# A change to a kernel

A Trainium2 kernel in raw Bass. Each change is traced through the code before it is run; then its result is given, and at the end why.

## The inputs

From the reference program:

~~~python
D_MODEL = 1024
BATCH = 1
SEQ = 512
DEPTH = 1
CHUNK = 64
POOL_WIDTH = D_MODEL // 2
POOL_GROUPS = 4
POOL_GROUP_DIM = POOL_WIDTH // POOL_GROUPS
POOL_WINDOWS = (2, 4, 8, 16)
CONV_WIDTH = D_MODEL // 2
CONV_K = 31
D_FF = 4 * D_MODEL
IN_COLS = POOL_WIDTH + 2 * CONV_WIDTH + 2 * D_MODEL
EPS = 1e-6
DEPTH_2 = 2
N_A_LAYERS = DEPTH_2 // 2
N_B_LAYERS = DEPTH_2 - N_A_LAYERS
A_HEADS = 8
A_DK = 128
A_DV = 128
A_CONV = 4
A_CHUNK = 64
A_QK = A_HEADS * A_DK
A_V = A_HEADS * A_DV
A_IN = 2 * A_QK + 2 * A_V + 2 * A_HEADS
B_HEADS = 16
B_KV_HEADS = 4
B_GROUP = B_HEADS // B_KV_HEADS
B_DH = 64
B_WINDOW = 128
B_BLOCK = 128
FFN_DIM = 2816
FFN_CONV = 3
_drawn_inputs = setup_inputs
def setup_inputs(seed=0):
    out = dict(first_inputs(seed))
    for name, value in second_inputs(seed + 1).items():
        if name != "x":
            out[name + "_2"] = value
    return out
def setup_inputs(seed=0):
    import zlib
    import numpy as np
    out = dict(_drawn_inputs(seed))
    spreads = {}
    factors = {'conv_ln_b': 5.376,
     'a_onorm_2': 3.128,
     'kv_norm_2': 4.917,
     'kv_b_2': 5.575,
     'b_norm_2': 8.0,
     'b_b_q_2': 8.0,
     'b_b_o_2': 14.699,
     'f_conv_b_2': 4.492,
     'b_sinks_2': 8.0}
    for name, (base, spread) in spreads.items():
        noise = np.random.default_rng([zlib.crc32(name.encode()), seed]).standard_normal(out[name].shape)
        drawn = base * np.exp(spread * noise) if base else spread * noise
        out[name] = __import__('jax').numpy.asarray(drawn.astype(out[name].dtype))
    for name, factor in factors.items():
        out[name] = (out[name] * factor).astype(out[name].dtype)
    return out
~~~

## The kernel

This version passes the check below. Parts that the changes do not touch are left out, as marked.

~~~python
from contextlib import ExitStack
import numpy as np
import concourse.bass as bass
from concourse import mybir
from concourse.alu_op_type import AluOpType as ALU
ACT = mybir.ActivationFunctionType
F32 = mybir.dt.float32
F32R = mybir.dt.float32r
P = 128
T = 512
NCH = T // P
D = 1024
# ... lines 13 to 17 left out
HEADS = 8
SLOTS = 4
LEAD = 2
# ... lines 21 to 28 left out
U_MLP = U_WO + 8
U_DELTA = U_MLP + 64
U_AOUT = U_DELTA + 32
# ... lines 32 to 60 left out
def build(nc, io):
    with ExitStack() as ctx:
# ... lines 63 to 67 left out
        for tag, squared, split in (("n0", 8, 8), ("ln", 4, 4), ("post0", 8, 0), ("n1", 8, 8), ("post1", 8, 0),
# ... lines 69 to 76 left out
            so_far["hi"] += split
# ... lines 78 to 88 left out
        def S(name):
            name = shared(name)[0]
            if name not in sems:
                sems[name] = ctx.enter_context(nc.semaphore(name))
            return sems[name]
        X = sb("X", KT * T)
        pairA = (sb("A_hi", KT * T, F32R), sb("A_lo", KT * T, F32R))
        pairB = (sb("B_hi", KT * T, F32R), sb("B_lo", KT * T, F32R))
        Y = sb("Y", KT * T)
        raw = sb("w_raw", SLOTS * 1024)
        w_hi = sb("w_hi", SLOTS * 1024, F32R)
        w_lo = sb("w_lo", SLOTS * 1024, F32R)
        par = sb("par", NPAR)
        half = sb("half", 8 + 96 + 22 * 3 + 22)
        cst = sb("cst", NCONST)
        ones = sb("ones", P)
        mhalf = sb("mhalf", 2 * NCH)
        R = sb("R", T)
        SQ = sb("SQ", 2 * T)
        SS = sb("SS", T)
        tok = sb("tok", 64)
        NSCR = 10260
        scr = sb("scr", NSCR)
        small = sb("small", 48 + KT * 16)
        rowp, tailw = small[:, 0:48], small[:, 48:48 + KT * 16]
        pw = (sb("pw_hi", 512, F32R), sb("pw_lo", 512, F32R))
        ps = [ctx.enter_context(nc.psum_tensor(f"ps{b}", [P, 512], F32)) for b in range(8)]
        def par_col(name, k=0):
            c = _cols[name][0] + k
            return par[:, c:c + 1] if isinstance(c, int) else par[:, bass.ds(c, 1)]
        def tile(buf, m, n=1):
            return buf[:, m * T:(m + n) * T] if isinstance(m, int) else buf[:, bass.ds(m * T, n * T)]
        ident = cst[:, C_ID:C_ID + P]
        tri = cst[:, C_TRI:C_TRI + P]
        TW = (pw[0][:, 0:KT * 16], pw[1][:, 0:KT * 16])
        o = 0
        def carve(n):
            nonlocal o
            o += n
            assert o <= NSCR, (o, NSCR)
            return scr[:, o - n:o]
        SG = carve(16 * T)
        UPW = T + 16
        VATH = carve(2 * T)
        VA, TH = VATH[:, 0:T], VATH[:, T:2 * T]
        TG = carve(2 * T)
        UP = [X[:, 4 * T + 2 * UPW:4 * T + 3 * UPW], VATH[:, 0:UPW], SQ[:, 0:UPW], Y[:, 4 * (T + CONV_K - 1) + T:4 * (T + CONV_K - 1) + T + UPW]]
        pwraw = SG[:, 0:512]
        PO = [SG[:, (8 + g) * T:(9 + g) * T] for g in range(4)]
        VPW = T + CONV_K - 1
        VP = Y[:, 0:4 * VPW]
        CTMP = Y[:, 4 * VPW + T:4 * VPW + 3 * T]
        CV = X[:, 0:4 * T]
        PAB = [X[:, 4 * T:4 * T + UPW], X[:, 4 * T + UPW:4 * T + 2 * UPW]]
        HS = [tile(Y, m) for m in range(4)] + [tile(X, m) for m in range(4, 8)]
        MS = SG[:, 0:2 * T]
        assert 4 * VPW + 3 * T <= KT * T
        block = ctx.enter_context(nc.Block())
        CREDIT = {"o_lo": 1, "t_lo": 1, "d_o1": 4, "d_o2": 1}
        for s in range(SLOTS):
            CREDIT[f"unit_done{s}"] = 1
            CREDIT[f"evac{s}"] = 1
        for name in ("mlp_sq", "gate_th"):
            CREDIT[name] = 4
        def count(name, n):
            return n + CREDIT.get(name, 0) + shared(name)[1]
        def credit(eng, *names):
            for name in names:
                eng.sem_inc(S(name), CREDIT[name])
        def rnd(base, i):
            assert base % SLOTS == 0
            return base // SLOTS + i
        def split_hi(act, r, s):
            act.wait_ge(S(f"raw_in{s}"), 16 * (r + 1))
            act.wait_ge(S(f"unit_done{s}"), count(f"unit_done{s}", r))
            c = slice(s * 1024, (s + 1) * 1024)
            nc.scalar.activation(w_hi[:, c], raw[:, c], ACT.Copy).then_inc(S(f"w_hi{s}"), 1)
        def split_lo(dve, r, s):
            dve.wait_ge(S(f"w_hi{s}"), count(f"w_hi{s}", r + 1))
# ... lines 168 to 180 stand in the diff
            pe.wait_ge(S(f"w_hi{s}"), count(f"w_hi{s}", r + 1))
            pe.wait_ge(S(f"w_lo{s}"), count(f"w_lo{s}", r + 1))
            pe.wait_ge(S(f"evac{(s + 2) % SLOTS}"), count(f"evac{(s + 2) % SLOTS}", r + 1 if s >= 2 else r))
        def blocks(pe, bank, s, pair, first, n, at=0, wait=None):
            for k in range(n):
                if wait:
                    wait(k)
                c = slice(s * 1024 + (at + k) * P, s * 1024 + (at + k + 1) * P)
                hi, lo = tile(pair[0], first + k), tile(pair[1], first + k)
                pe.matmul(ps[bank][:], w_hi[:, c], hi, start=k == 0, stop=False)
                pe.matmul(ps[bank][:], w_hi[:, c], lo, start=False, stop=False)
                last = pe.matmul(ps[bank][:], w_lo[:, c], hi, start=False, stop=k == n - 1)
            return last
        def part_blocks(pe, bank, s, pair, first, end, total=KT, wait=None):
            for k in range(first, end):
                if wait:
                    wait(k)
                c = slice(s * 1024 + k * P, s * 1024 + (k + 1) * P)
                hi, lo = tile(pair[0], k), tile(pair[1], k)
                pe.matmul(ps[bank][:], w_hi[:, c], hi, start=k == 0, stop=False)
                pe.matmul(ps[bank][:], w_hi[:, c], lo, start=False, stop=False)
                last = pe.matmul(ps[bank][:], w_lo[:, c], hi, start=False, stop=k == total - 1)
            return last
        def two_units(pe, r, pair, wait, late, n=KT):
            for s in range(2):
                unit_wait(pe, r, s)
                part_blocks(pe, s, s, pair, 0, n - late, n, wait)
            for s in range(2):
                part_blocks(pe, s, s, pair, n - late, n, n, wait).then_inc(S(f"unit_done{s}"), 1)
        def open_bank(s, spare):
            return s if s < 2 else spare + s - 2
        def open_segment(pe, r, s, pair, first, end, wait, spare):
            if first == 0:
                pe.wait_ge(S(f"w_hi{s}"), count(f"w_hi{s}", r + 1))
                pe.wait_ge(S(f"w_lo{s}"), count(f"w_lo{s}", r + 1))
                if s < 2:
                    pe.wait_ge(S(f"evac{s + 2}"), count(f"evac{s + 2}", r))
            last = part_blocks(pe, open_bank(s, spare), s, pair, first, end, KT, wait)
            if end == KT:
                last.then_inc(S(f"unit_done{s}"), 1)
        def open_hi(pe, r, s, pair, k, spare):
            if k == 0:
                pe.wait_ge(S(f"w_hi{s}"), count(f"w_hi{s}", r + 1))
                pe.wait_ge(S(f"w_lo{s}"), count(f"w_lo{s}", r + 1))
                if s < 2:
                    pe.wait_ge(S(f"evac{s + 2}"), count(f"evac{s + 2}", r))
            c = slice(s * 1024 + k * P, s * 1024 + (k + 1) * P)
            out = ps[open_bank(s, spare)][:]
            pe.matmul(out, w_hi[:, c], tile(pair[0], k), start=k == 0, stop=False)
            pe.matmul(out, w_lo[:, c], tile(pair[0], k), start=False, stop=False)
        def open_lo(pe, s, pair, k, spare):
            c = slice(s * 1024 + k * P, s * 1024 + (k + 1) * P)
            last = pe.matmul(ps[open_bank(s, spare)][:], w_hi[:, c], tile(pair[1], k), start=False, stop=k == KT - 1)
            if k == KT - 1:
                last.then_inc(S(f"unit_done{s}"), 1)
        def open_row(pe, tag):
            pe.wait_ge(S(tag + "_rt"), count(tag + "_rt", 1))
            spread(pe, tok[:, NCH:2 * NCH], 3).then_inc(S(tag + "_row"), 1)
        def open_loaded(pe, r, pair, tag, spare):
            wait = pair_wait(tag)(pe)
            for q in range(4):
                for s in range(q):
                    open_segment(pe, r, s, pair, 2 * q, 2 * q + 2, wait, spare)
                if q < 3:
                    open_segment(pe, r, q, pair, 0, 2 * q + 2, wait, spare)
            token_sums(pe, tag, KT, 2)
            open_segment(pe, r, 3, pair, 0, KT - 2, wait, spare)
            pe.wait_ge(S("cst_in"), count("cst_in", 16))
            open_row(pe, tag)
            open_segment(pe, r, 3, pair, KT - 2, KT, wait, spare)
        def open_by_tile(pe, r, pair, tag, spare):
            wait = pair_wait(tag)(pe)
            for k in range(KT):
# ... lines 254 to 261 left out
        def open_late(pe, r, pair, tag, spare, late=2):
            wait = pair_wait(tag)(pe)
            for s in range(3):
# ... lines 265 to 267 left out
                elif s == 2:
# ... lines 269 to 273 left out
        def unit_after_opening(pe, r, s, pair):
            pe.wait_ge(S(f"w_hi{s}"), count(f"w_hi{s}", r + 1))
            pe.wait_ge(S(f"w_lo{s}"), count(f"w_lo{s}", r + 1))
# ... lines 277 to 295 left out
        def norm_lo(dve, tag, g, pair, m):
            dve.wait_ge(S(tag + "_hi"), count(tag + "_hi", m + 1))
            nc.vector.scalar_tensor_tensor(out=tile(pair[1], m), in0=tile(X, m), scalar=par_col(g, m),
                                           in1=tile(pair[0], m).bitcast(F32), op0=ALU.mult, op1=ALU.subtract)\
# ... lines 300 to 376 left out
        HC = HEADS * NCH
# ... lines 378 to 380 left out
        NEA = carve(HEADS)
# ... lines 382 to 385 left out
        gc_rows = nc.dram_tensor("gc_rows", (HEADS, T), F32, kind="Internal").ap()
# ... lines 387 to 437 left out
        def delta_pe(pe, h, more):
            at = head_count(h)
            r = rnd(U_DELTA, h + 1)
            def out_part(s, first, end):
                if first == 0:
                    pe.wait_ge(S(f"w_hi{s}"), count(f"w_hi{s}", rnd(U_AOUT, 0) + 1))
                    pe.wait_ge(S(f"w_lo{s}"), count(f"w_lo{s}", rnd(U_AOUT, 0) + 1))
# ... lines 445 to 448 left out
            def part(s, first, n):
                if not more:
# ... lines 451 to 458 left out
            def fill(l, second):
                n = 2 * l + 4 + second
                part(n // KT, n % KT, 1)
# ... lines 462 to 471 left out
            part(0, 0, 2)
            pe.wait_ge(S("zeros"), count("zeros", ZEROS))
            for i in range(2):
# ... lines 475 to 478 left out
                part(0, 2 + 2 * i, 2)
# ... lines 480 to 562 left out
            for c in range(NCH):
# ... lines 564 to 575 left out
                if more:
                    part(2, 2 + c, 1)
                elif c:
# ... lines 579 to 583 left out
            if more:
                part(2, 6, 2)
                token_major_kq(pe, head_count(h + 1))
                part(3, 0, 3)
# ... lines 588 to 594 left out
            if more:
                part(3, 3, 5)
# ... lines 597 to 600 left out
        def conv_c0(act, h, k):
            act.wait_ge(S(f"evac{k}"), count(f"evac{k}", rnd(U_DELTA, h) + 1))
            nc.scalar.activation(AC[k % 2], AU[k % 2][:, APAD:APAD + T], ACT.Copy,
                                 scale=half[:, bass.ds(8 + (k * 8 + h) * 4 + 3, 1)]).then_inc(S("d_c0"), 1)
        def conv_tanh(act, h, k):
# ... lines 606 to 608 left out
            else:
                act.wait_ge(S(f"evac{k}"), count(f"evac{k}", rnd(U_DELTA, h) + 1))
# ... lines 611 to 634 left out
        def delta_act(act, h, more):
            at = head_count(h)
            a = nc.scalar
            r = rnd(U_DELTA, h + 1)
# ... lines 639 to 651 left out
            if more:
# ... lines 653 to 656 left out
            for l in range(1, 6):
                for i in range(2):
# ... lines 659 to 662 left out
                    else:
                        for b in range(2):
                            half_ = slice(64 * b, 64 * b + 64)
                            a.activation(two(TTF[:, 2 * i * P:2 * (i + 1) * P])[half_, :, half_],
                                         two(ps[6 + i][:, 0:P])[half_], ACT.Copy).then_inc(S("d_ttc"), 1)
                if more:
                    if l == 1:
                        conv_c0(act, h + 1, 0)
                    elif l == 2:
                        act.wait_ge(S("d_la"), at("d_la", 5))
                        decay_start(act, h + 1)
                    elif l == 3:
                        ahead(act, split_hi, r, 2)
                    elif l == 4:
                        decay_end(act, h + 1)
                    else:
                        conv_c0(act, h + 1, 1)
                        conv_tanh(act, h + 1, 0)
            for i in range(2):
                act.wait_ge(S("d_pw"), at("d_pw", i + 1))
                a.activation(WT[:, 2 * i * P:2 * (i + 1) * P], ps[4 + i][:, 0:2 * P], ACT.Copy, scale=-1.0)\
                    .then_inc(S("d_wt"), 1)
            if more:
                ahead(act, split_hi, r, 3)
                conv_tanh(act, h + 1, 1)
            else:
                for k in range(2):
                    ahead(act, split_hi, rnd(U_AOUT, 0), k)
            token_squares(act, at, "d_osq", "d_po", 1, 6, SUMO, SQO)
            if more:
                conv_c0(act, h + 1, 2)
            act.wait_ge(S("d_orow"), at("d_orow", 1))
            token_scale(act, "d_o1", KG, 6, lambda c: TK[:, 28 + c:29 + c])
            if more:
                kq_squares(act, head_count(h + 1))
                conv_tanh(act, h + 1, 2)
            act.wait_ge(S("d_o2"), at("d_o2", 1))
            a.activation(tile(pairB[0], h), O2, ACT.Copy).then_inc(S("o_hi"), 1)
            if more:
                conv_act(act, h + 1, 3)
        def conv_dve(dve, h, k, step, bank=None):
            at = head_count(h)
            v = nc.vector
            if step == 0:
                evacuate(dve, rnd(U_DELTA, h), k, AU[k % 2][:, APAD:APAD + T], 1.0, R[:], bank=bank)
            elif step < 4:
                tap = 3 - step
                if step == 1:
                    dve.wait_ge(S("d_c0"), at("d_c0", k + 1))
                else:
                    dve.wait_ge(S("d_tap"), at("d_tap", 3 * k + step - 1))
                v.scalar_tensor_tensor(out=AC[k % 2], in0=AU[k % 2][:, tap:tap + T],
                                       scalar=half[:, bass.ds(8 + (k * 8 + h) * 4 + tap, 1)],
                                       in1=AC[k % 2], op0=ALU.mult, op1=ALU.add).then_inc(S("d_tap"), 1)
            else:
                dve.wait_ge(S("d_th"), at("d_th", k + 1))
                out = [KQv[:, :, 1, :], KQv[:, :, 0, :], v3(VT)][k]
                v.scalar_tensor_tensor(out=out, in0=v3(AT[k % 2]), scalar=1.0, in1=v3(AC[k % 2]),
                                       op0=ALU.add, op1=ALU.mult).then_inc(S("d_qkv"), 1)
        def decay_mask(dve, h):
            dve.wait_ge(S("d_eg"), head_count(h)("d_eg", 1))
            nc.vector.tensor_tensor(v3(DT), v3(DT), over_chunks(cst[:, C_NEG:C_NEG + P]), ALU.add)\
                .then_inc(S("d_mask"), 1)
        def kq_scales(dve, h):
            at = head_count(h)
            v = nc.vector
            dve.wait_ge(S("d_sq"), at("d_sq", NCH))
            v.tensor_scalar(TK[:, 4:8], SUMK, EPS, None, ALU.add).then_inc(S("d_s1"), 1)
            dve.wait_ge(S("d_s1"), at("d_s1", 1))
            v.reciprocal(TK[:, 0:4], TK[:, 4:8]).then_inc(S("d_s1"), 1)
            dve.wait_ge(S("d_s1"), at("d_s1", 2))
            v.tensor_tensor(TK[:, 16:20], TK[:, 0:4], head_col(BETA, h, 0, 4), ALU.mult).then_inc(S("d_s1"), 1)
            dve.wait_ge(S("d_s1"), at("d_s1", 3))
            v.tensor_tensor(TK[:, 20:24], TK[:, 16:20], head_col(EKD, h, 0, 4), ALU.mult).then_inc(S("d_s1"), 1)
        def delta_dve(dve, h, more):
            at = head_count(h)
            v = nc.vector
            r = rnd(U_DELTA, h + 1)
            def conv(k, *steps):
# ... lines 742 to 750 stand in the diff
                g = ps[4 - c // 2][:, (c % 2) * 256:(c % 2 + 1) * 256].rearrange("p (n t) -> p n t", n=2)
                v.scalar_tensor_tensor(out=LAv[:, c, :, :], in0=g, scalar=TK[:, 16 + c:17 + c],
                                       in1=chunk(DT, c).unsqueeze(1).broadcast_to([P, 2, P]),
                                       op0=ALU.mult, op1=ALU.mult).then_inc(S("d_la"), 1)
                if c % 2:
                    i = c // 2
                    x = two(pair64(XB, i))
                    dve.wait_ge(S("d_la"), at("d_la", c + 1))
                    for b in range(2):
                        half_ = slice(64 * b, 64 * b + 64)
                        v.tensor_tensor(x[half_], LAv[half_, 2 * i:2 * i + 2, 0, half_],
                                        twice(level(0))[half_], ALU.mult).then_inc(S("d_x"), 1)
                    dve.wait_ge(S("d_x"), at("d_x", 2 * i + 2))
                    v.tensor_tensor(two(pair64(TTC, i)), twice(ident64), x, ALU.subtract).then_inc(S("d_tt"), 1)
            dve.wait_ge(S("d_th"), at("d_th", 4))
            v.scalar_tensor_tensor(out=GT, in0=AT[1], scalar=1.0, in1=AC[1], op0=ALU.add, op1=ALU.mult)\
                .then_inc(S("d_gate"), 1)
            v.tensor_tensor(v3(QD), KQv[:, :, 1, :], v3(EG), ALU.mult).then_inc(S("d_la"), 1)
            for l in range(1, 7):
                for i in range(2):
                    dve.wait_ge(S("d_px"), at("d_px", 2 * l - 1 + i))
                    if l < 6:
                        v.tensor_tensor(two(pair64(XB, i)), two(ps[4 + i][:, 0:P]), twice(level(l)), ALU.mult)\
# ... lines 774 to 782 stand in the diff
                elif l == 4:
                    conv(0, 2)
                elif l == 5:
                    conv(0, 3)
                else:
                    conv(1, 0)
                for i in range(2):
                    dve.wait_ge(S("d_pt"), at("d_pt", 2 * l - 1 + i))
                    if l < 6:
                        t = columns(pair64(TC, i), l, 0)
                        v.tensor_tensor(t, t, columns(ps[6 + i][:, 0:P], l, 0), ALU.subtract).then_inc(S("d_tt"), 1)
# ... lines 794 to 815 stand in the diff
                if c < NCH - 1:
                    dve.wait_ge(S("d_ps"), at("d_ps", c + 1))
                    add = ps[2][:, (c % 2 + 1) * P:(c % 2 + 2) * P]
                    if c == 0:
                        v.tensor_copy(ST[1], add).then_inc(S("d_s"), 1)
                    else:
                        dve.wait_ge(S("d_s"), at("d_s", c))
                        v.scalar_tensor_tensor(out=ST[(c + 1) % 2], in0=ST[c % 2], scalar=head_col(EGL, h, c),
                                               in1=add, op0=ALU.mult, op1=ALU.add).then_inc(S("d_s"), 1)
                if c == 0:
                    conv(1, 1)
                elif c == 1:
                    dve.wait_ge(S("d_la"), at("d_la", 5))
                    conv(0, 4)
                elif c == 2:
                    conv(1, 2)
                else:
# ... lines 833 to 841 stand in the diff
            v.scalar_tensor_tensor(out=TK[:, 12:16], in0=SUMO, scalar=1.0 / P, in1=TK[:, 8:12],
                                   op0=ALU.mult, op1=ALU.add).then_inc(S("d_oms"), 1)
            conv(2, 1, 2, 3)
            if more:
                kq_scales(dve, h + 1)
            dve.wait_ge(S("d_ro"), at("d_ro", 1))
            dve.wait_ge(S("o_lo"), at("o_lo", 0))
            v.scalar_tensor_tensor(out=O2, in0=ps[7][:], scalar=par_col("onorm"), in1=GT,
                                   op0=ALU.mult, op1=ALU.mult).then_inc(S("d_o2"), 1)
# ... lines 851 to 860 stand in the diff
            nc.gpsimd.tensor_tensor(tile(pairB[1], h), O2, tile(pairB[0], h).bitcast(F32), ALU.subtract)\
                .then_inc(S("o_lo"), 1)
        def evacuate(dve, r, k, out, scalar, in1, op1=ALU.mult, op0=ALU.mult, bank=None):
            evac_wait(dve, r, k)
            return nc.vector.scalar_tensor_tensor(out=out, in0=ps[k % 2 if bank is None else bank][:], scalar=scalar, in1=in1,
                                                  op0=op0, op1=op1).then_inc(S(f"evac{k}"), 1)
        def residual_pe(pe, base, pair, wait, n=KT, late=2, begun=False, closing=False):
            if begun:
                for s in range(2):
                    part_blocks(pe, s, s, pair, n - late, n, n, wait).then_inc(S(f"unit_done{s}"), 1)
            else:
                two_units(pe, rnd(base, 0), pair, wait, late, n)
            for i in range(2):
                for s in range(0 if i else 2, SLOTS - (closing and i)):
                    unit(pe, rnd(base, i), s, pair, n)
        def residual_act(act, base, tag, g, pair, end=False, opened=False):
            for i in range(2):
                for k in range(SLOTS):
                    m, r = 4 * i + k, rnd(base, i)
                    if opened and m < LEAD:
                        ahead(act, split_hi, r, k + LEAD)
                    elif not (end and m >= KT - LEAD or opened and m < SLOTS):
                        ahead(act, split_hi, r, k)
                    act.wait_ge(S(f"evac{k}"), count(f"evac{k}", r + 1))
                    if g:
                        nc.scalar.activation(tile(pair[0], m), tile(X, m), ACT.Copy, scale=par_col(g, m))\
                            .then_inc(S(tag + "_hi"), 1)
                    square(act, tag, m, tile(X, m))
        def residual_dve(dve, base, tag, g, pair, bias=None, end=False, opened=False):
            for i in range(2):
                for k in range(SLOTS):
                    m, r = 4 * i + k, rnd(base, i)
                    if not (end and m >= KT - LEAD or opened and m < SLOTS):
                        ahead(dve, split_lo, r, k)
                    evacuate(dve, r, k, tile(X, m), par_col(bias, m) if bias else 0.0, tile(X, m), ALU.add, ALU.add,
                             bank=open_bank(k, 4) if opened and i == 0 else k % 2)
                    if opened and m < LEAD:
                        ahead(dve, split_lo, r, k + LEAD)
                    if g and m:
                        norm_lo(dve, tag, g, pair, m - 1)
            if g:
                norm_lo(dve, tag, g, pair, KT - 1)
        FU = [AU[0][:, 0:T + FPAD], AU[1][:, 0:T + FPAD]]
        FC = AC
        FT = AT[0]
        PR = [KQ[:, 0:T], KQ[:, T:2 * T]]
        def ffn_bases(base):
            first = 0
            for n in MID_GROUPS:
                yield base, base + 2 * n, first, n
                base, first = base + 2 * n + 8, first + n
        def hidden_rounds(eng, base, first, n, one_round, opened=1):
            start = 0
            if first == 0:
                one_round(0, True)
                start = opened
            with eng.Fori(start, n // 2) as i:
                one_round(i, False)
        def ffn_pe(pe, L, base, inpair, mid, ntag, end=False):
            t = f"f{L}"
            for up, down, first, n in ffn_bases(base):
                def one_round(i, begin):
                    if begin:
                        open_late(pe, rnd(up, i), inpair, ntag, 4)
                        for s in range(SLOTS):
                            (unit_after_opening if s < 2 else unit)(pe, rnd(up, 1), s, inpair)
                        return
                    for s in range(SLOTS):
                        unit(pe, rnd(up, i), s, inpair)
                hidden_rounds(pe, up, first, n, one_round, opened=2)
                def wait_mid(k):
                    pe.wait_ge(S(t + "_hi"), count(t + "_hi", first + k + 1))
                    pe.wait_ge(S(t + "_lo"), count(t + "_lo", first + k + 1))
# ... lines 934 to 940 left out
        def ffn_act(act, L, base, mid, ntag, next_tag, next_g, next_pair, end=False):
            t = f"f{L}"
            for up, down, first, n in ffn_bases(base):
# ... lines 944 to 971 left out
                if first + n < 22:
                    with act.Fori(0, 2) as i:
# ... lines 974 to 977 left out
        def ffn_dve(dve, L, base, mid, ntag, next_tag, next_g, next_pair, end=False):
# ... lines 979 to 991 left out
            for up, down, first, n in ffn_bases(base):
# ... lines 993 to 1023 left out
                if first + n < 22:
                    with dve.Fori(0, 2) as i:
# ... lines 1026 to 1031 left out
        def ffn_pool(pool, L, base, mid):
            t = f"f{L}"
            for up, down, first, n in ffn_bases(base):
                with pool.Fori(0, n // 2) as i:
                    for j in range(2):
                        pool.wait_ge(S(t + "_hi"), count(t + "_hi", first + 2 * i + j + 1))
                        nc.gpsimd.tensor_tensor(tile(mid[1], 2 * i + j), PR[j],
                                                    tile(mid[0], 2 * i + j).bitcast(F32), ALU.subtract)\
# ... lines 1040 to 1095 left out
        def attention_pe(pe):
# ... lines 1097 to 1106 left out
            def part(m, first, end):
# ... lines 1108 to 1123 left out
            part(1, 0, 2)
            pe.wait_ge(S("v_t"), count("v_t", 2))
            scores_pe(pe, 0, 0)
            part(1, 2, 5)
            scores_pe(pe, 0, 1)
            part(1, 5, KT)
            part(2, 0, 2)
            for t in range(KT):
# ... lines 1132 to 1134 left out
                part(t + 2, cuts[0], cuts[1])
# ... lines 1136 to 1138 left out
                part(t + 2, cuts[1], cuts[2])
                transpose_pe(pe, t, 1)
                part(t + 2, cuts[2], cuts[3])
# ... lines 1142 to 1190 left out
        def attention_dve(dve):
# ... lines 1192 to 1251 left out
            def output_lo(t):
                dve.wait_ge(S("t_hi"), count("t_hi", t + 1))
                v.tensor_tensor(tile(pairA[1], t), ps[6 + t % 2][:], tile(pairA[0], t).bitcast(F32), ALU.subtract)\
# ... lines 1255 to 1265 left out
            for t in range(KT):
                more = t < KT - 1
                if more:
# ... lines 1269 to 1273 left out
                if more:
# ... lines 1275 to 1283 left out
        def second_block_pe(pe):
            wait_na = pair_wait("na")(pe)
            for k in range(KT):
                pe.wait_ge(S("na_hi"), count("na_hi", k + 1))
                for s in range(2):
                    open_hi(pe, rnd(U_DELTA, 0), s, pairA, k, 4)
# ... lines 1290 to 1292 left out
                c = slice(k * 16, (k + 1) * 16)
# ... lines 1294 to 1301 left out
            open_segment(pe, rnd(U_DELTA, 0), 2, pairA, 0, 3, wait_na, 4)
# ... lines 1303 to 1306 left out
            open_segment(pe, rnd(U_DELTA, 0), 2, pairA, 3, 6, wait_na, 4)
            open_row(pe, "na")
            open_segment(pe, rnd(U_DELTA, 0), 2, pairA, 6, KT, wait_na, 4)
            open_segment(pe, rnd(U_DELTA, 0), 3, pairA, 0, KT, wait_na, 4)
# ... lines 1311 to 1316 left out
            for s in range(2, SLOTS):
                pe.wait_ge(S(f"evac{s}"), count(f"evac{s}", rnd(U_DELTA, 0) + 1))
# ... lines 1319 to 1321 left out
            for h in range(HEADS - 1):
                delta_pe(pe, h, True)
            delta_pe(pe, HEADS - 1, False)
# ... lines 1325 to 1332 left out
        def second_block_act(act):
# ... lines 1334 to 1336 left out
            for k in range(2):
                ahead(act, split_hi, rnd(U_DELTA, 0), k)
            norm_act(act, "na", "a_norm", pairA, lambda e, m: e.wait_ge(S("x2"), count("x2", m + 1)))
            for k in range(2, SLOTS):
                ahead(act, split_hi, rnd(U_DELTA, 0), k)
# ... lines 1342 to 1368 left out
            with act.Fori(0, HEADS - 1) as h:
                delta_act(act, h, True)
            delta_act(act, HEADS - 1, False)
# ... lines 1372 to 1374 left out
            ffn_act(act, 1, U_FFN1, pairA, "n_f1", "fin", None, None, end=True)
        def second_block_dve(dve):
            v = nc.vector
            for u in AU:
                v.memset(u[:, 0:APAD], 0.0).then_inc(S("zeros"), 1)
            v.memset(TTF, 0.0).then_inc(S("zeros"), 1)
            levels = cst[64:P, C_LVL:C_LVL + 6 * P].rearrange("p (l b t) -> p l b t", l=6, b=2)
            v.tensor_copy(levels[:, :, 0, :], levels[:, :, 1, :]).then_inc(S("zeros"), 1)
            for b in range(2):
                half_ = slice(64 * b, 64 * b + 64)
                v.tensor_copy(ident64[half_], ident[half_, half_]).then_inc(S("zeros"), 1)
            dve.wait_ge(S("tail"), count("tail", 1))
            v.tensor_copy(DT[0:16, :], ps[6][0:16, :]).then_inc(S("tail_copy"), 1)
            token_mean(dve, "na", 2, D)
            for k in range(1, SLOTS):
                ahead(dve, split_lo, rnd(U_DELTA, 0), k)
            def hc(ap):
                return ap.rearrange("p (h c) -> p h c", c=NCH)
            dve.wait_ge(S("na_rt"), count("na_rt", 1))
            dve.wait_ge(S("tail_tok"), count("tail_tok", 1))
            for c in range(NCH):
                v.tensor_scalar(BA[:, c * 16:(c + 1) * 16], ps[6][:, c * 16:(c + 1) * 16],
                                tok[:, NCH + c:NCH + c + 1], None, ALU.mult).then_inc(S("g_v"), 1)
            dve.wait_ge(S("g_v"), count("g_v", 4))
            v.tensor_copy(hc(BETA), BAv[:, 0:8, :]).then_inc(S("g_v"), 1)
            v.tensor_tensor(hc(G), BAv[:, 8:16, :], rowp[:, 8:16].unsqueeze(2).broadcast_to([P, HEADS, NCH]),
                            ALU.add).then_inc(S("g_v"), 1)
            dve.wait_ge(S("g_v"), count("g_v", 6))
            v.scalar_tensor_tensor(out=Z1, in0=G, scalar=-1.0, in1=G, op0=ALU.mult, op1=ALU.max)\
                .then_inc(S("g_z"), 1)
            def conv0(k, *steps):
                for step in steps:
                    conv_dve(dve, 0, k, step, bank=open_bank(k, 4))
            dve.wait_ge(S("zeros"), count("zeros", ZEROS))
            dve.wait_ge(S("na_R"), count("na_R", 1))
            conv0(0, 0)
            conv0(1, 0)
            dve.wait_ge(S("g_act"), count("g_act", 4))
            v.scalar_tensor_tensor(out=Z1, in0=G, scalar=0.0, in1=Z2, op0=ALU.max, op1=ALU.add)\
                .then_inc(S("g_v"), 1)
            v.tensor_scalar(BETA, BETA, 0.5, 0.5, ALU.mult, ALU.add).then_inc(S("g_v"), 1)
            dve.wait_ge(S("g_v"), count("g_v", 8))
            v.tensor_tensor(hc(Z2), hc(Z1), NEA.unsqueeze(2).broadcast_to([P, HEADS, NCH]), ALU.mult)\
                .then_inc(S("g_v"), 1)
            dve.wait_ge(S("g_v"), count("g_v", 9))
            v.tensor_scalar(G, Z2, -1.0, None, ALU.mult).then_inc(S("g_tok"), 1)
            conv0(0, 1, 2, 3)
            conv0(0, 4)
            conv0(1, 1, 2, 3)
            conv0(1, 4)
            conv0(2, 0)
            dve.wait_ge(S("d_qkv"), count("d_qkv", 2))
            evacuate(dve, rnd(U_DELTA, 0), 3, AC[1], 0.5, R[:], bank=open_bank(3, 4))
            dve.wait_ge(S("g_sum"), count("g_sum", 2))
            dve.wait_ge(S("g_done"), count("g_done", 3))
            v.tensor_tensor(EKD, ps[6][:, 128:128 + HC], NGC, ALU.add).then_inc(S("ekd_sub"), 1)
            conv0(2, 1, 2, 3, 4)
            dve.wait_ge(S("g_done"), count("g_done", 4))
            decay_mask(dve, 0)
            kq_scales(dve, 0)
            with dve.Fori(0, HEADS - 1) as h:
                delta_dve(dve, h, True)
            delta_dve(dve, HEADS - 1, False)
            residual_dve(dve, U_AOUT, "nf0", "f_norm0", pairA, opened=True)
            ffn_dve(dve, 0, U_FFN0, pairB, "nf0", "kv", "kv_norm", pairA)
            attention_dve(dve)
            ffn_dve(dve, 1, U_FFN1, pairA, "n_f1", "fin", None, None, end=True)
            token_mean(dve, "fin", 4, D)
            dve.wait_ge(S("fin_row"), count("fin_row", 1))
            dve.wait_ge(S("fin_sq"), count("fin_sq", 8))
            for m in range(KT):
                v.scalar_tensor_tensor(out=tile(X, m), in0=tile(X, m), scalar=par_col("final", m), in1=ps[5][:],
                                           op0=ALU.mult, op1=ALU.mult).then_inc(S("final"), 1)
# ... lines 1448 to 1455 stand in the diff
            sum_squares(pool, "kv", KT)
            token_rsqrt(pool, "kv")
            sum_squares(pool, "n_f1", KT)
            token_rsqrt(pool, "n_f1")
            ffn_pool(pool, 1, U_FFN1, pairA)
            sum_squares(pool, "fin", KT)
            token_rsqrt(pool, "fin")
        @block.sync
        def _(sp):
            sp.dma_start(par[:], io["par"]).then_inc(S("par_in"), 16)
            for q in range(SLOTS):
                sp.dma_start(tile(X, 2 * q, 2), io["xT"][:, 2 * q * T:2 * (q + 1) * T]).then_inc(S(f"x_in{q}"), 16)
                sp.dma_start(raw[:, q * 1024:(q + 1) * 1024], io["ws"][q]).then_inc(S(f"raw_in{q}"), 16)
            sp.dma_start(cst[:], io["cst"]).then_inc(S("cst_in"), 16)
            sp.dma_start(rowp, io["row"].broadcast_to([P, 48])).then_inc(S("row_in"), 16)
            sp.dma_start(tailw, io["tail"]).then_inc(S("row_in"), 16)
            sp.dma_start(pwraw, io["pw"]).then_inc(S("pw_in"), 16)
            with sp.Fori(1, U_END // SLOTS) as r:
                for s in range(SLOTS):
                    sp.wait_ge(S(f"w_lo{s}"), count(f"w_lo{s}", r))
                    sp.dma_start(raw[:, s * 1024:(s + 1) * 1024],
                                 io["ws"][bass.ds(r * SLOTS + s, 1)].rearrange("a p n -> p (a n)"))\
                        .then_inc(S(f"raw_in{s}"), 16)
            for m in range(0, KT, 2):
                sp.wait_ge(S("final"), count("final", m + 2))
                sp.dma_start(io["out"][:, m * T:(m + 2) * T], tile(X, m, 2)).then_inc(S("out"), 16)
            sp.wait_ge(S("out"), 16 * (KT // 2))
        @block.tensor
        def _(pe):
            credit(pe, *(f"unit_done{s}" for s in range(SLOTS)))
            pe.wait_ge(S("const"), count("const", 2))
            def glu_round(i, first):
                if first:
                    open_loaded(pe, rnd(U_GLU, i), pairA, "n0", 6)
                    return
                for s in range(SLOTS):
                    (unit_after_opening if s < 2 else unit)(pe, rnd(U_GLU, i), s, pairA)
            glu_round(0, True)
            glu_round(1, False)
            for s in range(SLOTS):
                unit(pe, rnd(U_POOL, 0), s, pairA)
            def gate_round(i):
                for s in range(SLOTS):
                    unit(pe, rnd(U_GATE, i), s, pairA)
            def mix(g):
                pe.wait_ge(S("pooled_lo"), count("pooled_lo", g + 1))
                if g > 1:
                    pe.wait_ge(S("mixed_lo"), count("mixed_lo", g - 1))
                c = slice(g * P, (g + 1) * P)
                hi, lo = tile(pairB[0], g), tile(pairB[1], g)
                b = 2 + g % 2
                pe.matmul(ps[b][:], pw[0][:, c], hi, start=True, stop=False)
                pe.matmul(ps[b][:], pw[0][:, c], lo, start=False, stop=False)
                pe.matmul(ps[b][:], pw[1][:, c], hi, start=False, stop=True).then_inc(S("mix_done"), 1)
            gate_round(0)
            gate_round(1)
            pe.wait_ge(S("pw_hi"), count("pw_hi", 1))
            pe.wait_ge(S("pw_lo"), count("pw_lo", 1))
            mix(0)
            mix(1)
            gate_round(2)
            mix(2)
            mix(3)
            gate_round(3)
            def branch(s, half_, first, wait=None):
                return blocks(pe, s % 2 + 2 * half_, s, pairB, first, 4, 4 * half_, wait=wait)
            for j in range(4):
                pe.wait_ge(S("conv_out"), count("conv_out", j + 1))
                last = pe.matmul(ps[4][:], ones[:], tile(CV, j), start=j == 0, stop=j == 3)
            last.then_inc(S("ln_mean"), 1)
            pe.wait_ge(S("mixed_lo"), count("mixed_lo", 4))
            for s in range(SLOTS):
# ... lines 1528 to 1537 left out
            for k in range(4):
                pair_wait("ln")(pe)(k)
                for s in range(2):
                    for half_ in range(2):
                        c = slice(s * 1024 + (4 * half_ + k) * P, s * 1024 + (4 * half_ + k + 1) * P)
                        hi, lo = tile(pairB[0], k), tile(pairB[1], k)
                        out = ps[s + 2 * half_][:]
                        pe.matmul(out, w_hi[:, c], hi, start=k == 0, stop=False)
                        pe.matmul(out, w_hi[:, c], lo, start=False, stop=False)
                        last = pe.matmul(out, w_lo[:, c], hi, start=False, stop=k == 3)
# ... lines 1548 to 1573 left out
            with pe.Fori(1, 3) as g:
# ... lines 1575 to 1580 left out
        def _(act):
# ... lines 1582 to 1622 left out
            for i in range(4):
                for k in range(SLOTS):
# ... lines 1625 to 1630 left out
                    elif i > 1 and k == 0:
# ... lines 1632 to 1704 left out
            with act.Fori(1, 3) as g:
# ... lines 1706 to 1709 left out
        def _(dve):
# ... lines 1711 to 1767 left out
            def split_ahead(u):
                if u + LEAD not in POOL_SPLIT_UNITS:
                    split_lo(dve, (u + LEAD) // SLOTS, (u + LEAD) % SLOTS)
            glu_round(0, True)
            dve.wait_ge(S("pw_hi"), count("pw_hi", 1))
            v.tensor_tensor(pw[1][:], pwraw, pw[0][:].bitcast(F32), ALU.subtract).then_inc(S("pw_lo"), 1)
# ... lines 1774 to 1781 left out
            def mixed_lo(g):
                dve.wait_ge(S("mixed_hi"), count("mixed_hi", g + 1))
                v.scalar_tensor_tensor(out=tile(pairB[1], 4 + g), in0=ps[2 + g % 2][:], scalar=par_col("pool_scale", g),
                                       in1=tile(pairB[0], 4 + g).bitcast(F32), op0=ALU.mult, op1=ALU.subtract)\
# ... lines 1786 to 1819 left out
            def ln_lo(j):
                dve.wait_ge(S("ln_hi"), count("ln_hi", j + 1))
                v.tensor_tensor(tile(pairB[1], j), tile(CV, j), tile(pairB[0], j).bitcast(F32), ALU.subtract)\
# ... lines 1823 to 1898 left out
            with dve.Fori(1, 3) as g:
# ... lines 1900 to 1902 left out
            v.tensor_tensor(TW[1], tailw, TW[0].bitcast(F32), ALU.subtract).then_inc(S("pw_lo"), 1)
# ... lines 1904 to 1910 left out
            ahead(dve, split_lo, rnd(U_DELTA, 0), 0)
            second_block_dve(dve)
        @block.gpsimd
        def _(pool):
# ... lines 1915 to 1922 left out
            for g, window in enumerate(POOL_WINDOWS):
# ... lines 1924 to 1946 left out
                g_.tensor_tensor(PO[g], dst[:, 16:UPW], u[:, 16:UPW], ALU.subtract).then_inc(S("pooled"), 1)
                pool.wait_ge(S("pooled"), count("pooled", g + 1))
            for g in range(4):
                pool.wait_ge(S("pooled_hi"), count("pooled_hi", g + 1))
                g_.tensor_tensor(tile(pairB[1], g), PO[g], tile(pairB[0], g).bitcast(F32), ALU.subtract)\
                    .then_inc(S("pooled_lo"), 1)
            for u in POOL_SPLIT_UNITS:
                r, s = u // SLOTS, u % SLOTS
                pool.wait_ge(S(f"w_hi{s}"), count(f"w_hi{s}", r + 1))
                c = slice(s * 1024, (s + 1) * 1024)
                g_.tensor_tensor(w_lo[:, c], raw[:, c], w_hi[:, c].bitcast(F32), ALU.subtract)\
                    .then_inc(S(f"w_lo{s}"), 1)
            sum_squares(pool, "ln", 4)
            token_rsqrt(pool, "ln")
            def lo_part(tag, m, src, dst, ready=None):
                pool.wait_ge(S(tag + "_hi"), count(tag + "_hi", ready if ready is not None else m + 1))
                g_.tensor_tensor(tile(dst[1], m), src, tile(dst[0], m).bitcast(F32), ALU.subtract)\
# ... lines 1964 to 1970 left out
            with pool.Fori(0, 4) as g:
# ... lines 1972 to 1979 left out
def _pack(inp):
# ... lines 1981 to 2006 left out
    for h in range(HEADS):
        for part in range(4):
            put(_blocks(a_in, 0, 8, 8 * part + h))
# ... lines 2010 to 2088 left out
~~~

## The check

Each version is built for the chip and then run in the instruction-level simulator with its race detector on. The run must end, and the outputs must be finite and agree with the reference within bounds. A version can fail by a data race, a semaphore race, a deadlock, NaN or inf, wrong values, a read of memory that it has not written, or a refusal by the build. The simulator fills memory that was never written with NaN and refuses most reads of bytes that still belong to an earlier tile.

## Change 1, to the kernel above

~~~diff
--- before.py
+++ after.py
@@ -168,13 +168,11 @@
             c = slice(s * 1024, (s + 1) * 1024)
             nc.vector.tensor_tensor(w_lo[:, c], raw[:, c], w_hi[:, c].bitcast(F32), ALU.subtract)\
                 .then_inc(S(f"w_lo{s}"), 1)
-        def split_lo_half(dve, r, s, part):
-            if part == 0:
-                dve.wait_ge(S(f"w_hi{s}"), count(f"w_hi{s}", r + 1))
-            c = slice(s * 1024 + part * 512, s * 1024 + (part + 1) * 512)
-            last = nc.vector.tensor_tensor(w_lo[:, c], raw[:, c], w_hi[:, c].bitcast(F32), ALU.subtract)
-            if part:
-                last.then_inc(S(f"w_lo{s}"), 1)
+        def split_lo_pool(pool, r, s):
+            pool.wait_ge(S(f"w_hi{s}"), count(f"w_hi{s}", r + 1))
+            c = slice(s * 1024, (s + 1) * 1024)
+            nc.gpsimd.tensor_tensor(w_lo[:, c], raw[:, c], w_hi[:, c].bitcast(F32), ALU.subtract)\
+                .then_inc(S(f"w_lo{s}"), 1)
         def ahead(eng, split, r, k):
             split(eng, r + (k + LEAD) // SLOTS, (k + LEAD) % SLOTS)
         def unit_wait(pe, r, s):
@@ -742,9 +740,6 @@
                 if more:
                     for step in steps:
                         conv_dve(dve, h + 1, k, step)
-            def split(k, part):
-                if more:
-                    split_lo_half(dve, r + (k + LEAD) // SLOTS, (k + LEAD) % SLOTS, part)
             dve.wait_ge(S("d_gram"), at("d_gram", 1))
             for c in range(NCH):
                 dve.wait_ge(S("d_dt"), at("d_dt", c + 1))
@@ -774,9 +769,7 @@
                             .then_inc(S("d_x"), 1)
                     else:
                         v.tensor_copy(pair64(XB, 2 + i)[64:P], ps[4 + i][64:P, 0:P]).then_inc(S("d_x"), 1)
-                if l == 1:
-                    split(0, 0)
-                elif l == 2:
+                if l == 2:
                     conv(0, 0)
                 elif l == 3:
                     conv(0, 1)
@@ -794,22 +787,13 @@
                     else:
                         v.tensor_scalar(two(TTF[:, 2 * i * P:2 * (i + 1) * P])[0:64, :, 64:P],
                                         two(ps[6 + i][:, 0:P])[0:64], -1.0, None, ALU.mult).then_inc(S("d_tt"), 1)
-                if l == 1:
-                    split(0, 1)
-                elif l == 2:
-                    split(1, 0)
-                elif l == 3:
-                    split(1, 1)
+                if l == 3:
                     dve.wait_ge(S("d_sq"), at("d_sq", 2 * NCH))
                     v.tensor_scalar(TK[:, 8:12], SUMQ, EPS, EPS * P, ALU.add, ALU.mult)\
                         .then_inc(S("d_sq_eps"), 1)
                 elif l == 4:
                     if more:
                         decay_mask(dve, h + 1)
-                elif l == 5:
-                    split(2, 0)
-                else:
-                    split(2, 1)
             for c in range(NCH):
                 dve.wait_ge(S("d_pv"), at("d_pv", c + 1))
                 v.tensor_copy(VN[c % 2], ps[3 + 4 * (c % 2)][:, 0:P]).then_inc(S("d_vn"), 1)
@@ -833,9 +817,7 @@
                     conv(1, 3)
                 if c < 2 and not more:
                     ahead(dve, split_lo, rnd(U_AOUT, 0), c)
-            split(3, 0)
             conv(1, 4)
-            split(3, 1)
             conv(2, 0)
             dve.wait_ge(S("d_osq"), at("d_osq", NCH))
             dve.wait_ge(S("d_sq_eps"), at("d_sq_eps", 1))
@@ -851,10 +833,14 @@
             conv(2, 4)
             if more:
                 evacuate(dve, r, 3, AC[1], 0.5, R[:])
-        def delta_pool(pool, h):
+        def delta_pool(pool, h, more):
             at = head_count(h)
+            r = rnd(U_DELTA, h + 1)
             pool.wait_ge(S("d_s1"), at("d_s1", 1))
             nc.gpsimd.tensor_tensor(TK[:, 24:28], TK[:, 4:8], mhalf[:, 4:8], ALU.pow).then_inc(S("d_sqk"), 1)
+            if more:
+                for k in range(SLOTS):
+                    ahead(pool, split_lo_pool, r, k)
             pool.wait_ge(S("d_oms"), at("d_oms", 1))
             nc.gpsimd.tensor_tensor(TK[:, 28:32], TK[:, 12:16], mhalf[:, 0:4], ALU.pow).then_inc(S("d_orow"), 1)
             pool.wait_ge(S("o_hi"), at("o_hi", 1))
@@ -1448,8 +1434,9 @@
         def second_block_pool(pool):
             sum_squares(pool, "na", KT)
             token_rsqrt(pool, "na")
-            with pool.Fori(0, HEADS) as h:
-                delta_pool(pool, h)
+            with pool.Fori(0, HEADS - 1) as h:
+                delta_pool(pool, h, True)
+            delta_pool(pool, HEADS - 1, False)
             sum_squares(pool, "nf0", KT)
             token_rsqrt(pool, "nf0")
             ffn_pool(pool, 0, U_FFN0, pairB)
~~~

### Trace

1. The hunks in order.
   - `split_lo_half` (DVE) goes and `split_lo_pool` arrives: reads `raw`, `w_hi`, writes `w_lo` slot s, waits `w_hi{s}`, increments `w_lo{s}`.
   - The helper `split` in `delta_dve` goes.
   - The split calls at l = 1, 2, 3, 5, 6 go. `conv(0, 0)`, the `d_sq` wait and `decay_mask` stay.
   - `split(3, 0)` and `split(3, 1)` around `conv(1, 4)` go.
   - `delta_pool` gains `more` and `r`, and four splits between `d_sqk` and the `d_oms` wait.
   - The Pool head loop becomes `Fori(0, HEADS - 1)` plus a peeled head 7.

2. Is the set of units the same? `ahead` gives round r + (k+2)//4, slot (k+2)%4, with r = rnd(U_DELTA, h+1). Let B be the U_DELTA base round.
   - Head 0: r = B+1, so k = 0..3 gives (B+1, 2), (B+1, 3), (B+2, 0), (B+2, 1).
   - Head 3: (B+4, 2), (B+4, 3), (B+5, 0), (B+5, 1).
   - Head 6: (B+7, 2), (B+7, 3), (B+8, 0), (B+8, 1).
   - U_AOUT = U_DELTA + 32 is round B+8, whose slots 2 and 3 DVE still splits in head 7 by `ahead(dve, split_lo, rnd(U_AOUT, 0), c)`.
   - Before head 0, DVE has done (B,2), (B,3), (B+1,0), (B+1,1).

   No unit is missed or doubled. Pool runs seven trips with splits and one without, matching DVE and ACT.

3. Can two engines' increments of one `w_lo{s}` change places? For slot 2, DVE makes the increment for round B and Pool the one for B+1. Pool waits `w_hi2` for B+1. ACT's `split_hi` waits `raw_in2` at 16*(B+2), and that DMA is issued only after `sp.wait_ge(S(f"w_lo{s}"), count(f"w_lo{s}", r))` with r = B+1, which needs DVE's increment. The return at head 7 is alike: DVE's (B+8, 2) waits on a `w_hi2` whose load waited for Pool's (B+7, 2). Slots 0 and 1 return in the later `residual_dve` rounds through the same chain. Each wait value is met by one increment; closed.

4. Is the memory ordered?
   - `w_lo` slot s is overwritten after `w_hi{s}`, and `split_hi` first waits `unit_done{s}` for the preceding round, so PE has finished reading the old w_lo.
   - SP overwrites `raw` only after `w_lo{s}`, which follows both ACT's read (through `w_hi`) and Pool's.
   - ACT cannot rewrite `w_hi` before the next load, which waits for Pool.
   - PE waits for both semaphores before its first block.

   Every byte Pool reads has a writer ahead of its wait.

5. Is the operation legal on Pool? All operands are SBUF; the existing POOL_SPLIT_UNITS code has the same operand types. The Trainium skill's GPSIMD page warns that consecutive Pool instructions do not synchronise the cores. Neighbours are `TK[:, 24:28]` from `TK[:, 4:8]`, and `TK[:, 28:32]` from `TK[:, 12:16]`; the splits touch only `raw`, `w_hi`, `w_lo`. No split reads what another Pool instruction wrote. Closed.

6. Does Pool's order close a circle? The splits precede `d_orow`, so `d_orow` of head h now needs `w_hi1` of round r+1. ACT issues `ahead(act, split_hi, r, 3)` after the `d_wt` copies and before `act.wait_ge(S("d_orow"), ...)`. That split needs `unit_done1` of round r. PE's `fill` uses n = 2l+4+second: n = 6, 7 end slot 0 at l = 1, and n = 8..15 cover slot 1, ending at l = 5. These precede the output row. Slots 0 and 1 of round r were split one head earlier, for head 0 by DVE.

7. Does PE starve at slot 2, which `fill` first reaches at l = 6 with n = 16? Its `w_lo2` of round r comes from Pool's k = 0, after `o_lo` of head h-1 and `d_s1` of head h. `o_hi` of h-1 comes from ACT's preceding head, and `d_s1` comes from `kq_scales` in DVE's preceding head. Neither needs PE's part(2) in head h. ACT's lines for k = 0 and 1 are left out; the old DVE code waited on them around l = 1 and l = 2, while ACT's printed l = 1 and l = 2 branches hold no split. The printed k = 2 and k = 3 sites follow in Pool's order. SP's load of (r+1, 1) needs `w_lo1` of round r and loads before it in sequence, all freed by earlier splits. No circle appears.

8. The removed DVE waits on `w_hi` also told DVE how far ACT had gone. Does another access lean on them?
   - `conv(0, 0)` at l = 2 writes AU[0]. Its last ACT reader is `conv_c0` for k = 2 of head h, already waited by `d_c0` in `conv(2, 1, ...)`.
   - `conv(0, 1)` at l = 3 waits `d_c0` for head h+1, issued by ACT at l = 1.
   - `conv(1, 1)` at c = 0 waits the second `d_c0`, from ACT's l = 5, later than the k = 2 split at l = 3.
   - `conv(1, 4)` waits `d_th` at 2, and that tanh follows the k = 3 split in ACT's order.
   - TC, XB and TTF writes keep `d_pt` and `d_px`; `TK[:, 8:12]` keeps `d_sq`; `decay_mask` keeps `d_eg`.

   The bank readers in ACT's left-out prelude cannot be checked, and nothing printed ties them to the old split wait.

9. Can `TK[:, 4:8]` be rewritten before Pool reads it, now that Pool may lag? `kq_scales(h+1)` waits `d_sq`, whose `kq_squares(h+1)` in ACT follows the `d_orow` wait of head h. Pool makes `d_orow` after `d_sqk` in its program, and for completion the TK[24:28] consumer is in left-out lines. That ordering is unaltered; the splits only put more between the two. `O2` is guarded by `o_lo` at 0, also unaltered. The removed splits fed no semaphore but `w_lo`.

10. Weighing. The riskiest new access is Pool's write of `w_lo` on a semaphore DVE also increments. It is closed by SP's `w_lo` wait ahead of the load, ACT's `raw_in` and `unit_done` waits, and Pool's `w_hi` wait. The remaining doubt is an ordering in left-out lines that leaned on DVE's early wait. The forecast is that the version passes.

Verdict before the run: it passes the check (chance of passing: 86 in 100).

### Result

The version deadlocked.

~~~text
DeadlockException: Deadlock detected!
simulate(): machine quiescent with 11 timeline(s) still parked — deadlock:
  Core 0: PE waits for DVE, DVE waits for PE.
  The program has branches, so an instruction said to be still to come may never run.
  Core 0: PE is stuck at I-3263 (EventSemaphore, just before kernel.py:485): d_tt (Sem163) is 2 and must be >= 3. DVE I-13381 (TensorTensor, kernel.py:759) adds 1 on each pass of its loop, and DVE is stuck in that loop at I-13415; 27 more instructions would add to it.
  Core 0: DVE is stuck at I-13415 (TensorScalarPtr, kernel.py:851): unit_done1 (Sem119) is 29 and must be >= 30. PE I-3408 (Matmult, kernel.py:200) would add 1, but comes 132 instructions after I-3263, where PE is stuck; 35 more instructions would add to it.
  Core 0: ACT is stuck at I-10709 (Activation, kernel.py:660): d_ttr (Sem171) is 0 and must be >= 1. PE I-3278 (Matmult, kernel.py:493) would add 1, but comes 15 instructions after I-3263, where PE i
~~~

## Trying a fix

The message has PE wanting `d_tt` at 3 while it is 2, and DVE parked in `evacuate` on `unit_done1`, 29 against 30. Two `d_tt` increments come from the `c % 2` branches; the third belongs to l = 1. Change 1 deleted the `if l == 1:` arm with `split(0, 0)` and made `elif l == 2:` the head of the chain. The closing `else:`, formerly reached only at l = 6, now also takes l = 1 and runs `conv(1, 0)`. That waits for slot 1 of the next head, which PE fills with n = 8 to 15, after the l = 1 `d_tt` it awaits. The ACT line, on `d_ttr`, is cut short. The repair must confine `conv(1, 0)` to l = 6; naming l there needs no dummy arm. The second chain lost its `else:`, so it holds no like slip.

~~~diff
--- before.py
+++ after.py
@@ -778,5 +778,5 @@
                 elif l == 5:
                     conv(0, 3)
-                else:
+                elif l == 6:
                     conv(1, 0)
                 for i in range(2):
~~~

With the arm bound to l = 6, DVE goes from the l = 1 XB products straight to the `d_tt` updates, so PE advances and finishes slot 1 before `conv(1, 0)` waits for it. Each convolution step runs once per head again, which restores the `evac1` count. All four splits stay on Pool. The remaining risk is an ordering in left-out lines that leaned on the removed DVE splits; the printed waits show none, so a pass is likelier. Chance of passing: 85 in 100.

The patched version passed the check.

The run confirms that confining `conv(1, 0)` to l = 6 removes the deadlock, and that the four Pool splits then pass this check; the patched version was not run on a chip. The patch cures the fault: it restores the trip at which DVE makes the call and adds no wait. It gives up neither an overlap nor a part of the change. The printed code shows no other place to mend.

## Why change 1 failed

A bare `else` takes every value that no earlier arm names; that is the meaning of Python's chain when the kernel is built. The deleted first arm, besides its split, had kept l = 1 out of it. The cycle is one of plain waits in program order, so a chip would hang too; the Trainium skill's page on debugging hangs lists an unsatisfiable set of waits as a cause. Not run on a chip.

The trace in hindsight. Step 1 recorded that `conv(0, 0)` stays, but not that the bare `else` before `conv(1, 0)` widens. No step ran that chain for l = 1. Step 8 listed `conv(0, 0)`, `conv(0, 1)`, `conv(1, 1)` and `conv(1, 4)` and passed over `conv(1, 0)`.

Step 6 already held the deciding fact: slot 1 ends at l = 5. It had to be set beside `evacuate` in step 0 of `conv_dve`, and beside the l = 1 `d_tt` increment that follows the chain. Step 7's "No circle appears" looked only at the Pool splits and is false for the version. Step 8's survey of moved DVE waits was therefore incomplete. The recounts of units in step 2 and of `fill` in step 6 stand, and the Pool split itself also stands in the patched version. Step 10 put the main risk in the Pool split and the remaining doubt in left-out lines, and its forecast of a pass is false: the fault stands in a printed chain.

To carry over. When a deletion removes any arm of an if/elif chain that ends in a bare `else`, run the chain for every loop value and check which value now reaches the `else`. Then test the waits of the call it reaches against the producer's progress at that trip.
